# A change to a kernel

A Trainium2 kernel in raw Bass. Each change is traced through the code before it is run; then its result is given, and at the end why.

## The inputs

From the reference program:

~~~python
D_MODEL = 1024
BATCH = 1
SEQ = 512
DEPTH = 2
N_MIXERS = 2
N_GLA_LAYERS = (DEPTH + 1) // 2
N_SWA_LAYERS = DEPTH // 2
GLA_HEADS = 4
GLA_DK = D_MODEL // 2
GLA_DV = D_MODEL
GLA_HK = GLA_DK // GLA_HEADS
GLA_HV = GLA_DV // GLA_HEADS
GLA_GATE_RANK = 16
GLA_GATE_NORMALIZER = 16.0
GLA_CHUNK = 64
GLA_IN = 2 * GLA_DK + 2 * GLA_DV + GLA_GATE_RANK
SWA_HEAD_DIM = 64
SWA_Q_HEADS = D_MODEL // SWA_HEAD_DIM
SWA_GROUP = 8
SWA_KV_HEADS = SWA_Q_HEADS // SWA_GROUP
SWA_WINDOW = 128
SWA_BLOCK = SWA_WINDOW
SWA_IN = (SWA_Q_HEADS + 2 * SWA_KV_HEADS) * SWA_HEAD_DIM
D_FF = 4 * D_MODEL
NORM_EPS = 1e-6
POOL_WINDOWS = (2, 4, 8, 16)
POOL_GROUP = D_MODEL // 8
POOL_WIDTH = POOL_GROUP * len(POOL_WINDOWS)
SSM_D_INNER = D_MODEL
SSM_HEAD_DIM = 64
SSM_HEADS = SSM_D_INNER // SSM_HEAD_DIM
SSM_GROUPS = 2
SSM_STATE = 128
SSM_CONV = 4
SSM_CHUNK = 128
SSM_CONV_DIM = SSM_D_INNER + 2 * SSM_GROUPS * SSM_STATE
EVEN_IN = POOL_WIDTH + SSM_D_INNER + SSM_CONV_DIM + SSM_HEADS
def setup_inputs(seed=0):
    out = dict(first_inputs(seed))
    for name, value in second_inputs(seed + 1).items():
        if name != "x":
            out[name + "_2"] = value
    return out
def setup_inputs(seed=0):
    import zlib
    import numpy as np
    out = dict(_drawn_inputs(seed))
    spreads = {}
    factors = {'gla_b_gate_up': 8.0,
     'swa_sinks': 7.274,
     'pool_scale_2': 3.714,
     'conv_b_2': 8.0,
     'd_skip_2': 8.0,
     'ssm_norm_w_2': 4.522,
     'q_norm_w_2': 8.0,
     'kv_norm_w_2': 5.023,
     'fgate_b_2': 29.944}
    for name, (base, spread) in spreads.items():
        noise = np.random.default_rng([zlib.crc32(name.encode()), seed]).standard_normal(out[name].shape)
        drawn = base * np.exp(spread * noise) if base else spread * noise
        out[name] = __import__('jax').numpy.asarray(drawn.astype(out[name].dtype))
    for name, factor in factors.items():
        out[name] = (out[name] * factor).astype(out[name].dtype)
    return out
~~~

## The kernel

This version passes the check below. Parts that the changes do not touch are left out, as marked.

~~~python
from contextlib import ExitStack
import numpy as np
import concourse.bass as bass
from concourse import mybir
F32 = mybir.dt.float32
F32R = mybir.dt.float32r
U32 = mybir.dt.uint32
BF16 = mybir.dt.bfloat16
ALU = mybir.AluOpType
ACT = mybir.ActivationFunctionType
AX = mybir.AxisListType.X
P = 128
T = 512
NT = 4
D = 1024
NEG = -1.0e30
ALPHA = 4.0 ** 0.25
NS = 6
# ... lines 19 to 25 stand in the diff
R_BG, R_GN, R_BV, R_SINK, R_DTB, R_ALOG, R_DSK, R_FB = 0, 512, 768, 896, 912, 928, 944, 960
NR_ = 968
def shape_constants():
# ... lines 29 to 59 left out
        self.sem, self.link = sem, link
        self.ops, self.n, self.seen = [], 0, {}
    def wait(self, *producers):
        for p in producers:
            if p is None:
                continue
            if isinstance(p, list):
                self.wait(*p)
                continue
            sem, value = p
            if self.seen.get(sem.name, 0) < value:
                self.seen[sem.name] = value
                self.ops.append((0, sem, value))
    def do(self, ins, *producers, sig=True, free=False):
        self.wait(*producers)
        if self.link and self.n and not free:
            self.wait((self.sem, self.n))
        if sig:
            self.n += 1
            self.ops.append((1, ins, self.sem, 1))
            return (self.sem, self.n)
        self.ops.append((1, ins, None, 0))
    def dma(self, out, in_, sem, *producers):
        self.wait(*producers)
        self.ops.append((1, lambda e, out=out, in_=in_: e.dma_start(out, in_), sem, 16))
# ... lines 85 to 92 left out
def program(nc, d, out):
    with ExitStack() as ctx:
# ... lines 95 to 108 left out
        X = sb("X", [P, NT, D])
        Y = sb("Y", [P, NT, D])
        TB = sb("TB", [P, 2, D])
# ... lines 112 to 118 left out
        CK = sb("CK", [P, NCONST])
        VC = sb("VC", [P, NV])
        ROWS = sb("ROWS", [P, NR_])
        ST = sb("ST", [P, 256])
        JUNK = sb("JUNK", [P, D])
        SM = sb("SM", [P, 3, 4, 8])
        NSINK = sb("NSINK", [P, 16])
        MB = sb("MB", [P, 7 * P], BF16)
        gb_off = base[0]
        GB = sb("GB", [P, 3, D])
# ... lines 129 to 131 left out
        PS = [ctx.enter_context(nc.psum_tensor(f"PS{i}", [P, 512], F32)) for i in range(8)]
# ... lines 133 to 141 left out
        IDENT = CK[:, C_ID:C_ID + P]
        TRIB = CK[:, C_TRIB:C_TRIB + P]
# ... lines 144 to 147 left out
        SWAM = CK[:, C_SWA:C_SWA + 2 * P]
# ... lines 149 to 153 left out
        gQ = take("Q", [P, 4, T])
        gK = take("K", [P, 4, T])
        gKI = take("KI", [P, 4, T])
        gKE = take("KE", [P, NT, 4, P])
        gLA = take("LA", [P, NT, T])
        gG = take("G", [P, NT, D])
        gS = take("S", [P, 2, 4, 256])
        gAT = take("AT", [P, 2, 4, P])
        gGLR = take("GLR", [P, NT, 16])
        gGLT = JUNK[0:16, T:2 * T]
        gWG = take("WG", [16, T])
        gBL = take("BL", [P, 2, 4, 8])
# ... lines 166 to 175 left out
        eCV = take("CV", [P, 4, T])
# ... lines 177 to 208 left out
        def emission(stream):
# ... lines 210 to 213 left out
            sp = Queue(qsem["sp"], False)
            found = []
            nsem = [0]
            def load(q, pieces, *producers):
                s = sem(f"ld{nsem[0]}")
                nsem[0] += 1
                for o, i in pieces:
                    q.dma(o, i, s, *producers)
                return (s, 16 * len(pieces))
            def row(ap, n):
                return ap.rearrange("(o n) -> o n", o=1).broadcast_to((P, n))
            bf = [None] * 8
            conv_tok, used = {}, {}
            def wdma(i):
                if i >= len(stream):
                    return
                src = stream[i]
                for c, w, ap in src:
                    dst = WS[:, i % NS, c:c + w]
                    if len(ap.shape) == 3:
                        dst = dst.rearrange("p (a b) -> p a b", a=ap.shape[1])
                    sp.dma(dst, ap, wsem[i % NS], conv_tok.get(i - NS))
                wtot[i] = wtot.get(i - NS, 0) + 16 * len(src)
            def prep_act(i):
# ... lines 238 to 241 left out
                conv_tok[i] = [act.do(lambda e: e.activation(WH[:, s, 0:w], WS[:, s, 0:w], ACT.Copy),
                                      (wsem[s], wtot[i]), used.get(i - NS), free=True)]
            def prep_pool(i):
# ... lines 245 to 251 left out
                wdma(i + NS)
            def prep(i):
# ... lines 254 to 260 stand in the diff
                    w = max(c + n for c, n, _ in found[i])
                    return i, w, (w + mw - 1) // mw if kind == "F" else NT
# ... lines 263 to 280 left out
                if head is not None:
                    n0 = HEAD
                    slots = []
                    for hf in range(2):
                        for kc in range(HEAD):
# ... lines 286 to 290 left out
                            pe.wait(conv_tok.get(i), ready[kc][hf])
                            ms = range(nb) if kind == "F" else (2 * hf, 2 * hf + 1)
                            for m in ms:
                                if kc == 0:
                                    pe.wait(bf[banks[m]])
                                tok = three(i, w, kc, m, hf == 1 and m == ms[-1],
                                            slice(256 * hf, 256 * hf + 256) if kind == "F" else slice(0, T))
                            if hf == 1:
                                used[i] = tok
# ... lines 300 to 306 stand in the diff
                    for m in range(nb):
                        if kc == 0:
                            pe.wait(bf[banks[m]])
# ... lines 310 to 314 left out
                if on_token is not None:
                    slots = [slot(kc) for kc in range(n1, nk)]
                    for m in range(NT):
                        for q, (i, w, _) in enumerate(slots):
                            pe.wait(conv_tok.get(i), ready[n1 + q])
                            if n1 + q == 0:
                                pe.wait(bf[banks[m]])
# ... lines 322 to 329 left out
            def run(steps, fills):
                k = 0
                while True:
                    try:
                        next(steps)
                    except StopIteration as stop:
                        return stop.value
                    if k in fills:
                        fills[k]()
                    k += 1
            def gemm(*a, **k):
                steps = gemm_steps(*a, **k)
                while True:
                    try:
                        next(steps)
                    except StopIteration as stop:
                        return stop.value
            def cols(w, c0, n, rows=None):
                def src(kc):
                    return [(0, n, w[kc * P:(kc + 1) * P, c0:c0 + n])]
                return src
# ... lines 351 to 378 left out
            AHL = [(AH[:, k, :], AL[:, k, :]) for k in range(8)]
            def rstd(dst, src, n, eps, scale, *producers):
                a = dve.do(lambda e: e.tensor_scalar(src, src, scale, eps, ALU.mult, ALU.add), *producers)
                return pool.do(lambda e: e.tensor_tensor(dst, src, CK[:, C_PW:C_PW + n], ALU.pow), a)
# ... lines 383 to 404 stand in the diff
                hs = slice(256 * half, 256 * half + 256)
                for j in range(4):
                    b = banks[j]
                    pe.wait(bf[b])
                    for c in range(2):
                        for t in range(2):
                            pe.wait(toks[2 * half + t])
# ... lines 412 to 418 left out
                    else:
                        ks = (2 * j, 2 * j + 1)
                        ps = [PS[b][:, 256 * c:256 * c + 256] for c in range(2)]
                        a = [act.do(lambda e, k=k, p=ps[c]: e.activation(AH[:, k, hs], p, ACT.Copy, scale=vcol(gain + k)),
                                    tok, free, tvc, free=True) for c, k in enumerate(ks)]
# ... lines 424 to 429 left out
                    yield
            def drain(steps):
# ... lines 432 to 438 stand in the diff
                return dve.do(lambda e: e.tensor_scalar(o, i, 1.0 / D, 1e-6, ALU.mult, ALU.add), *producers, free=True)
            def norm_in(t, xt):
                return sumsq(X[:, t, :], JUNK[:, :], stc(5, t), xt)
            def norm_mid(t, tok):
                return pow_(stc(7, t), stc(6, t), ms_eps(stc(6, t), stc(5, t), tok))
            def norm_out(t, tok):
                return dve.do(lambda e: e.tensor_scalar(Y[:, t, :], X[:, t, :], stc(7, t), None, ALU.mult), tok, free=True)
            def y_tile(t, kc):
                return Y[:, t, kc * P:(kc + 1) * P]
            def x_tile(t, kc):
# ... lines 449 to 462 stand in the diff
                xn = list(xt)
                def put(t, cg, b, tok):
                    o, w = Y[:, t, cg * 512:(cg + 1) * 512], w_row[:, cg * 512:(cg + 1) * 512]
                    dst = stc(cg, t)
# ... lines 467 to 491 left out
                def V(t):
                    if gain is not None:
                        p2[t] = norm_mid(t, sq[t])
# ... lines 495 to 501 stand in the diff
                fr = [[None, None] for _ in range(8)]
                banks = nextb()
                def on_token(m, tok):
                    A(m, tok)
                    if m == 0:
                        B(0), Q(0)
                    elif m == 1:
                        V(0), B(1), Q(1), C(0)
                    else:
                        V(1), C(1)
# ... lines 512 to 556 left out
                done = run(gemm_steps("T", wsrc(0), nk, xs, banks, ready), fills)
# ... lines 558 to 561 left out
                def on_token(m, tok):
                    if m > 0:
                        B(m - 1)
                    A(m, tok)
# ... lines 566 to 582 left out
            BA, BB = [0, 1, 2, 3], [4, 5, 6, 7]
            bset = [0]
            def nextb():
                bset[0] ^= 1
                return BA if bset[0] else BB
# ... lines 588 to 628 left out
            def swiglu(layer, ready, mid, xt, last=None):
# ... lines 630 to 634 left out
                for g0, g1 in ((0, 6), (6, 11)):
# ... lines 636 to 665 left out
                    for cg in range(2):
                        banks = nextb()
                        done = gemm("T", wsrc(cg), nk, xs, banks, hr)
                        hfree = done
                        for t in range(NT):
                            b = banks[t]
                            o = X[:, t, cg * 512:(cg + 1) * 512]
                            v = dve.do(lambda e, o=o, b=b: e.scalar_tensor_tensor(o, o, ALPHA, PS[b][:, :], ALU.mult,
# ... lines 674 to 856 stand in the diff
                n, ns, npt = len(units), 4, len(PTB)
                pd = [None] * n
                before = [(pe.sem, pe.n), (act.sem, act.n), (dve.sem, dve.n)]
# ... lines 860 to 881 left out
                for u in range(n + 8):
# ... lines 883 to 893 left out
                    if 0 <= v < n:
# ... lines 895 to 906 left out
                        if hs2 is G2["units"][-1]:
                            gs = G2["i"] % 3
                            dv = pd[v]
                            if G2["sink"] is not None:
                                dv = dve.do(lambda e, gs=gs: e.tensor_tensor(SM[:, gs, 2, :], SM[:, gs, 2, :],
# ... lines 912 to 930 left out
                    if u < n:
                        src = PS[b][:, 0:H * W]
                        S = SB_[:, k, 0:H * W]
# ... lines 934 to 980 left out
            def head_units(W):
                H = 512 // W
# ... lines 983 to 1012 left out
            def swa_group(t, kv):
                W = P if t == 0 else 2 * P
# ... lines 1015 to 1052 left out
            done = gemm("T", cols(w, 0, 512), 8, AHL, bA, ready, head=mid)
            U = TB[:, :, :].rearrange("p a (b n) -> p (a b) n", b=2)
            ut = []
            for t in range(NT):
                v = dve.do(lambda e, t=t, b=bA[t]: e.tensor_copy(U[:, t, :], PS[b][:, :]), done[t], (act.sem, act.n))
                bf[bA[t]] = [v]
                ut.append(v)
            cvf = [None] * 4
# ... lines 1061 to 1080 stand in the diff
                    tok = pe.do(lambda e, t=t: e.transpose(PS[b][:, t * P:(t + 1) * P], eCV[:, c % 4, t * P:(t + 1) * P],
                                                           IDENT), sig=(t == 3))
                cvf[c % 4] = tok
                v = dve.do(lambda e: e.tensor_copy(eXS[:, :, c * P:(c + 1) * P],
                                                   PS[b][:, :].rearrange("p (t n) -> p t n", t=NT)), tok, free=True)
                bf[b] = [v]
# ... lines 1087 to 1097 stand in the diff
            def dt_chain():
                b = bB[0]
                pe.wait(bf[b], tdt)
# ... lines 1101 to 1103 left out
                bias = ROWS[:, R_DTB:R_DTB + 16].rearrange("p (o e) -> p o e", o=1).broadcast_to((P, NT, 16))
# ... lines 1105 to 1143 left out
            def acs_rows():
                b = bB[0]
                pe.wait(bf[b], D_["acs"])
                for t in range(NT):
                    tok = pe.do(lambda e, t=t: e.transpose(PS[b][0:16, t * P:(t + 1) * P], DT[2][:, t, :], IDENT),
                                sig=(t == 3))
# ... lines 1150 to 1161 stand in the diff
                for t in range(NT):
                    zt[t][cg] = act.do(lambda e, t=t, b=banks[t]: e.activation(Y[:, t, cg * 512:(cg + 1) * 512],
                                                                              PS[b][:, :], ACT.Silu), done[t], xt,
# ... lines 1165 to 1171 stand in the diff
            xe = [[None] * 3 for _ in range(2)]
            def heads(ap):
                return ap.rearrange("p (e v) -> p e v", v=64)
# ... lines 1175 to 1287 left out
            for u in range(18):
# ... lines 1289 to 1307 left out
                if v >= 0:
                    k = v % 3
                    pe.wait(md[v], xst[v // 8])
                    for t in range(NT):
                        if v % 8 == 0:
                            pe.wait(bf[bB[t]])
# ... lines 1314 to 1318 left out
            tgb = load(act, [(GB[:, 0, :], row(d["ln_mix_g_2"][0], D)), (GB[:, 1, :], row(d["ln_mix_b_2"][0], D))],
                       (pool.sem, pool.n), (dve.sem, dve.n))
            xs = [(ePH[:, k, :], ePL[:, k, :]) for k in range(4)] + AHL
            fr = [[None, None] for _ in range(8)]
            free_s = [(pe.sem, pe.n), (dve.sem, dve.n)]
            def ssm_feat():
                for half in range(2):
                    drain(feat_half(y_tile, yn, half, bB, V_SN, fr, free_s))
            bset[0] = 0
            xt, ready, mid = ln_close(lambda cg: cols(d["even_w_out_2"][0], cg * 512, 512), 12, xs, pr + fr, ALPHA,
                                      GB[:, 0, :], GB[:, 1, :], tgb, xt, fills={3: ssm_feat})
            xt, ready, mid = swiglu(0, ready, mid, xt)
            w = d["odd_w_in_2"][0]
            hdone = (pe.sem, pe.n)
# ... lines 1333 to 1489 left out
        found, _ = emission([])
# ... lines 1491 to 1510 left out
    k_const, k_band, k_rope = shape_constants()
# ... lines 1512 to 1529 left out
~~~

## The check

Each version is built for the chip and then run in the instruction-level simulator with its race detector on. The run must end, and the outputs must be finite and agree with the reference within bounds. A version can fail by a data race, a semaphore race, a deadlock, NaN or inf, wrong values, a read of memory that it has not written, or a refusal by the build. The simulator fills memory that was never written with NaN and refuses most reads of bytes that still belong to an earlier tile. The race detector takes semaphore waits and drains, with what follows from them, as order. Queue order serves between TensorE's matmuls and transposes, except in the row-tile case below; on another engine it does not order a compute instruction's write after an earlier compute instruction's read, whatever the distance. It also counts as data races, when nothing orders them, two engines on one PSUM bank and 32-partition quadrant, reads included; two matmuls from different row tiles of one tiling mode into one bank and quadrant; and two Pool instructions in which different Q7 cores both read or both write the same 16 partitions, the cores being counted from each operand's start partition. A wait on an engine's compute instruction covers its earlier compute instructions. Most reads of SBUF or PSUM bytes last written under another tensor's name are refused, padding included.

## Change 1, to the kernel above

~~~diff
--- before.py
+++ after.py
@@ -19,7 +19,7 @@
 HEAD = 6
 TAIL = 6
 RW = 512
-C_ID, C_TRIB, C_TRI, C_ONE, C_NEGM, C_NEGC, C_SWA, C_PW = 0, 128, 256, 384, 512, 640, 768, 1024
+C_ID, C_PW, C_TRIB, C_TRI, C_ONE, C_NEGM, C_NEGC, C_SWA = 0, 128, 144, 272, 400, 528, 656, 784
 NCONST = 1040
 V_MIXPRE, V_MLPPRE, V_BQ, V_BK, V_PSC, V_CW, V_CB, V_SN, V_QN, V_KN = 0, 16, 32, 40, 42, 46, 94, 106, 114, 118
 NV = 120
@@ -254,7 +254,7 @@
                 prep_act(i)
                 prep_pool(i)
             wtot = {}
-            def gemm_steps(kind, src, nk, xs, banks, ready, mw=P, head=None, on_token=None, finish=None):
+            def gemm_steps(kind, src, nk, xs, banks, ready, mw=P, head=None, on_token=None, finish=None, tail=None):
                 def slot(kc):
                     i = len(found)
                     found.append(src(kc))
@@ -300,7 +300,7 @@
                                 prep(i + NS)
                     yield
                 if on_token is not None:
-                    n1 = max(n0, nk - TAIL)
+                    n1 = max(n0, nk - (tail or TAIL))
                 for kc in range(n0, n1):
                     i, w, nb = slot(kc)
                     pe.wait(conv_tok.get(i), ready[kc])
@@ -383,22 +383,23 @@
             def sumsq(src, junk, dst, *producers):
                 return act.do(lambda e: e.activation(junk, src, ACT.Square, accum_out=dst), *producers)
             free_a = None
-            tx = [load(sp, [(X[:, t, :], d["x"][0, t * P:(t + 1) * P, :])]) for t in range(NT)]
-            tk = load(act, [(CK[:, :], d["k_const"])])
+            def load_x(t):
+                return load(sp, [(X[:, t, :], d["x"][0, t * P:(t + 1) * P, :])])
+            tx = [load_x(0), load_x(1)]
+            tki = load(act, [(CK[:, 0:C_PW + 16], d["k_const"][:, 0:C_PW + 16])])
             vr = TB[0:NV, 0, 0:P]
-            tv = load(sp, [(vr, d["k_vecs"])])
+            tv = load(act, [(vr, d["k_vecs"])])
+            for i in range(4):
+                wdma(i)
+            tx += [load_x(2), load_x(3)]
+            for i in range(4, NS):
+                wdma(i)
+            tk = load(act, [(CK[:, C_PW + 16:], d["k_const"][:, C_PW + 16:])])
             tr = load(act, [(ROWS[:, :], row(d["k_rows"], NR_))])
             twg = load(act, [(gWG[:, :], d["gla_w_gate_up"][0, :, :])])
-            for i in range(NS):
-                wdma(i)
-            tvt = pe.do(lambda e: e.transpose(PS[0][:, 0:NV], vr, CK[0:NV, C_ID:C_ID + NV]), tv, tk)
+            tvt = pe.do(lambda e: e.transpose(PS[0][:, 0:NV], vr, CK[0:NV, C_ID:C_ID + NV]), tv, tki)
             tvc = dve.do(lambda e: e.tensor_copy(VC[:, :], PS[0][:, 0:NV]), tvt)
             bf[0] = [tvc]
-            for i in range(NS):
-                prep(i)
-            act.do(lambda e: e.activation(MB[:, 0:2 * P], SWAM, ACT.Copy), tk)
-            tmb = act.do(lambda e: e.activation(MB[:, 2 * P:3 * P], IDENT, ACT.Copy), tk)
-            tns = dve.do(lambda e: e.tensor_scalar(NSINK[:, :], ROWS[:, R_SINK:R_SINK + 16], -1.0, None, ALU.mult), tr)
             def vcol(c):
                 return VC[:, c:c + 1]
             def feat_half(src, toks, half, banks, gain, ready, free):
@@ -432,7 +433,7 @@
                 for _ in steps:
                     pass
             def pow_(o, i, *producers):
-                return pool.do(lambda e: e.tensor_tensor(o, i, CK[:, C_PW:C_PW + 1], ALU.pow), *producers, tk)
+                return pool.do(lambda e: e.tensor_tensor(o, i, CK[:, C_PW:C_PW + 1], ALU.pow), *producers, tki)
             def stc(k, t):
                 return ST[:, 96 + 4 * k + t:97 + 4 * k + t]
             def ms_eps(o, i, *producers):
@@ -449,14 +450,17 @@
                 return X[:, t, kc * P:(kc + 1) * P]
             def first_norm(xt, gain):
                 toks = [None] * NT
-                for t in range(NT):
-                    a = norm_in(t, xt[t])
-                    toks[t] = norm_out(t, norm_mid(t, a))
+                def tile(t):
+                    toks[t] = norm_out(t, norm_mid(t, norm_in(t, xt[t])))
+                tile(0), tile(1)
+                for i in range(NS):
+                    prep(i)
                 ready = [[None, None] for _ in range(8)]
                 banks = nextb()
                 drain(feat_half(y_tile, toks, 0, banks, gain, ready, None))
+                tile(2), tile(3)
                 return ready, lambda: drain(feat_half(y_tile, toks, 1, banks, gain, ready, None))
-            def rms_close(wsrc, nk, xs, ready, other, w_row, wtok, xt, gain, free=None):
+            def rms_close(wsrc, nk, xs, ready, other, w_row, wtok, xt, gain, free=None, mid=None):
                 yw = [[None, None] for _ in range(NT)]
                 e0, p1, xn, sq, p2, hn = ([None] * NT for _ in range(6))
                 tb = [None] * NT
@@ -495,7 +499,7 @@
                 def C(t):
                     hn[t] = norm_out(t, p2[t]) if gain is not None else xn[t]
                 banks = nextb()
-                done = gemm("T", wsrc(0), nk, xs, banks, ready)
+                done = gemm("T", wsrc(0), nk, xs, banks, ready, head=mid)
                 for t in range(NT):
                     a = put(t, 0, banks[t], done[t])
                     e0[t] = ms_eps(stc(2, t), stc(0, t), a)
@@ -674,183 +678,209 @@
                                                                                  ALU.add), done[t], ot[t], free=True)
                             bf[b] = [v]
                             ot[t] = [ot[t], v]
-            free_s = None
             ready, mid = first_norm(tx, V_MIXPRE)
             w = d["gla_w_in"][0]
-            banks = nextb()
-            tok = gemm("F", cols(w, 0, 512), 8, AHL, banks, ready, head=mid)
-            qt = []
+            gA = nextb()
+            gB = nextb()
+            done = gemm("F", cols(w, 0, 512), 8, AHL, gA, ready, head=mid)
+            act.do(lambda e: e.activation(MB[:, 0:2 * P], SWAM, ACT.Copy), tk)
+            tmb = act.do(lambda e: e.activation(MB[:, 2 * P:3 * P], IDENT, ACT.Copy), tki)
+            tns = dve.do(lambda e: e.tensor_scalar(NSINK[:, :], ROWS[:, R_SINK:R_SINK + 16], -1.0, None, ALU.mult), tr)
+            tgb = load(act, [(GB[:, 0, :], row(d["ln_mix_post"][0], D)), (GB[:, 1, :], row(d["ln_mlp_post"][0], D))])
+            tz = pool.do(lambda e: e.memset(gAT[:, :, :, :], 0.0))
+            qt, kt, kx, ke, vt = [], [], [], [], []
             for h in range(4):
-                v = dve.do(lambda e, h=h, b=banks[h]: e.tensor_scalar(gQ[:, h, :], PS[b][:, :], 128.0 ** -0.5, None,
-                                                                      ALU.mult), tok)
-                bf[banks[h]] = [v]
+                v = dve.do(lambda e, h=h: e.tensor_scalar(gQ[:, h, :], PS[gA[h]][:, :], 128.0 ** -0.5, None, ALU.mult),
+                           done[h])
+                bf[gA[h]] = [v]
                 qt.append(v)
-            banks = nextb()
-            tok = gemm("T", cols(w, 3072, 16), 8, AHL, banks, ready)
-            lr = []
-            for t in range(NT):
-                v = dve.do(lambda e, t=t, b=banks[t]: e.tensor_copy(gGLR[:, t, :], PS[b][:, 0:16]), tok)
-                bf[banks[t]] = [v]
-                lr.append(v)
-            banks = nextb()
-            tok = gemm("F", cols(w, 512, 512), 8, AHL, banks, ready)
-            kt = []
+            def rsrc(kc):
+                r = slice(kc * P, (kc + 1) * P)
+                return [(0, 16, w[r, 3072:3088]), (16, 112, w[r, 0:112])]
+            done = gemm("F", rsrc, 8, AHL, [gB[0]], ready)
+            tgl = dve.do(lambda e: e.tensor_copy(gGLT, PS[gB[0]][0:16, :]), done[0])
+            bf[gB[0]] = [tgl]
+            la, lz = [None] * NT, [None] * NT
+            def gate_in(t):
+                b = gA[t]
+                tok = pe.do(lambda e: e.matmul(PS[b][:, :], gGLT[:, t * P:(t + 1) * P], gWG[:, :], start=True, stop=True),
+                            tgl, twg, bf[b])
+                la[t] = dve.do(lambda e: e.tensor_tensor(gLA[:, t, :], PS[b][:, :], ROWS[:, R_BG:R_BG + 512], ALU.add), tok,
+                               tr)
+                bf[b] = [la[t]]
+            def gate_act(f, **k):
+                for t in range(NT):
+                    src = gLA if f == ACT.Abs else gKI
+                    lz[t] = act.do(lambda e, t=t: e.activation(gKI[:, t, :], src[:, t, :], f, **k), la[t], lz[t], free=True)
+                    if f == ACT.Ln:
+                        la[t] = dve.do(lambda e, t=t: e.scalar_tensor_tensor(gLA[:, t, :], gLA[:, t, :], 0.0, gKI[:, t, :],
+                                                                             ALU.min, ALU.subtract), lz[t])
+            gC = gB[1:] + gB[:1]
+            done = run(gemm_steps("F", cols(w, 512, 512), 8, AHL, gC, ready),
+                       {2: lambda: (gate_in(0), gate_in(1)), 3: lambda: (gate_in(2), gate_in(3)),
+                        4: lambda: gate_act(ACT.Abs), 5: lambda: gate_act(ACT.Exp, scale=-1.0),
+                        6: lambda: gate_act(ACT.Ln, bias=1.0)})
             for h in range(4):
-                v = dve.do(lambda e, h=h, b=banks[h]: e.tensor_copy(gK[:, h, :], PS[b][:, :]), tok)
-                bf[banks[h]] = [v]
+                v = act.do(lambda e, h=h: e.activation(gK[:, h, :], PS[gC[h]][:, :], ACT.Copy), done[h], free=True)
+                bf[gC[h]] = [v]
                 kt.append(v)
-            vt = []
-            for cg in range(2):
-                banks = nextb()
-                tok = gemm("T", cols(w, 1024 + cg * 512, 512), 8, AHL, banks, ready)
+            gE = [TB[:, j // 2, (j % 2) * 512:(j % 2) * 512 + 512] for j in range(4)]
+            ef = [tvc] * 4
+            bl = []
+            def decays(h):
+                b = gB[h]
+                pe.wait(bf[b], la, tk)
                 for t in range(NT):
-                    v = dve.do(lambda e, t=t, cg=cg, b=banks[t]: e.tensor_copy(Y[:, t, cg * 512:(cg + 1) * 512],
-                                                                               PS[b][:, :]), tok)
+                    tok = pe.do(lambda e, t=t: e.matmul(PS[b][:, t * P:(t + 1) * P], gLA[:, t, h * P:(h + 1) * P], TRIB,
+                                                        start=True, stop=True), sig=(t == 3))
+                b3 = PS[b][:, :].rearrange("p (n c) -> p n c", c=64)
+                j = [(3 * h + k) % 4 for k in range(3)]
+                a0 = act.do(lambda e: e.activation(gE[j[0]], PS[b][:, :], ACT.Exp, scale=1.0 / 16), tok, ef[j[0]], free=True)
+                a1 = act.do(lambda e: e.activation(gE[j[1]], PS[b][:, :], ACT.Exp, scale=-1.0 / 16), tok, ef[j[1]], free=True)
+                v = dve.do(lambda e: e.tensor_copy(gBL[:, 0, h, :], b3[:, :, 63]), a1, free=True)
+                v = dve.do(lambda e: e.tensor_tensor(
+                    gE[j[2]].rearrange("p (n c) -> p n c", c=64),
+                    gBL[:, 0, h, :].rearrange("p (n o) -> p n o", o=1).broadcast_to((P, 8, 64)), b3, ALU.subtract), v,
+                    ef[j[2]], free=True)
+                bf[b] = [v]
+                bl.append(v)
+                a2 = act.do(lambda e: e.activation(gE[j[2]], gE[j[2]], ACT.Exp, scale=1.0 / 16), v, free=True)
+                q = pool.do(lambda e: e.tensor_tensor(gQ[:, h, :], gQ[:, h, :], gE[j[0]], ALU.mult), a0, qt[h], free=True)
+                kx.append([q, dve.do(lambda e: e.tensor_tensor(gKI[:, h, :], gK[:, h, :], gE[j[1]], ALU.mult), a1, kt[h], la,
+                                     free=True)])
+                ke.append(dve.do(lambda e: e.tensor_tensor(gK[:, h, :], gK[:, h, :], gE[j[2]], ALU.mult), a2, kx[h], free=True))
+                ef[j[0]], ef[j[1]], ef[j[2]] = q, kx[h], ke[h]
+            def v_evac(cg, banks, done):
+                for t in range(NT):
+                    v = act.do(lambda e, t=t: e.activation(Y[:, t, cg * 512:(cg + 1) * 512], PS[banks[t]][:, :], ACT.Copy),
+                               done[t], free=True)
                     bf[banks[t]] = [v]
                     vt.append(v)
-            gt = [[] for _ in range(NT)]
-            for cg in range(2):
-                banks = nextb()
-                tok = gemm("T", cols(w, 2048 + cg * 512, 512), 8, AHL, banks, ready)
-                free_a = tok
-                for t in range(NT):
-                    o = gG[:, t, cg * 512:(cg + 1) * 512]
-                    a = act.do(lambda e, o=o, b=banks[t]: e.activation(o, PS[b][:, :], ACT.Silu), tok)
-                    bf[banks[t]] = [a]
-                    gn = ROWS[:, R_GN:R_GN + 256].rearrange("p (o v) -> p o v", o=1).broadcast_to((P, 2, 256))
-                    o3 = o.rearrange("p (h v) -> p h v", h=2)
-                    gt[t].append(pool.do(lambda e, o3=o3, gn=gn: e.tensor_tensor(o3, o3, gn, ALU.mult), a, tr))
+            done = run(gemm_steps("T", cols(w, 1024, 512), 8, AHL, gA, ready),
+                       {3: lambda: decays(0), 4: lambda: decays(1), 6: lambda: decays(2), 7: lambda: decays(3)})
+            v_evac(0, gA, done)
+            tket = [None] * NT
+            def end_keys(t):
+                b = gA[t]
+                pe.wait(bf[b], ke)
+                for h in range(4):
+                    tok = pe.do(lambda e, h=h: e.transpose(PS[b][:, h * P:(h + 1) * P], gK[:, h, t * P:(t + 1) * P], IDENT),
+                                sig=(h == 3))
+                tket[t] = dve.do(lambda e: e.tensor_copy(gKE[:, t, :, :].rearrange("p h a -> p (h a)"), PS[b][:, :]), tok,
+                                 free=True)
+                bf[b] = [tket[t]]
+            done = run(gemm_steps("T", cols(w, 1536, 512), 8, AHL, gB, ready),
+                       {4: lambda: end_keys(0), 5: lambda: end_keys(1), 6: lambda: end_keys(2), 7: lambda: end_keys(3)})
+            tdec = act.do(lambda e: e.activation(gBL[:, 1, :, :], gBL[:, 0, :, :], ACT.Exp, scale=1.0 / 16), bl)
+            v_evac(1, gB, done)
+            sready, inter = [None] * 9, [None] * 9
+            trib_u = TRIB.bitcast(U32).rearrange("p (o c) -> p o c", o=1).broadcast_to((P, 4, P))
+            att, at_free, od = [None] * NT, [None, None], [None] * NT
+            ob = [gB[3], gB[3], gB[0], gB[0]]
+            def scores(t):
+                ts, k, b = slice(t * P, (t + 1) * P), t % 2, gB[0]
+                pe.wait(bf[b], kx)
+                for h in range(4):
+                    tok = pe.do(lambda e, h=h: e.matmul(PS[b][:, h * P:(h + 1) * P], gKI[:, h, ts], gQ[:, h, ts],
+                                                        start=True, stop=True), sig=(h == 3))
+                att[t] = dve.do(lambda e: e.copy_predicated(gAT[:, k, :, :], trib_u,
+                                                            PS[b][:, :].rearrange("p (h c) -> p h c", h=4)),
+                                tok, tz, at_free[k], free=True)
+                bf[b] = [att[t]]
+            def state(n):
+                t, rs_ = n // 2, slice(64 * (n % 2), 64 * (n % 2) + 64)
+                for h in range(4):
+                    b = gB[1 + h // 2]
+                    if h % 2 == 0:
+                        pe.wait(bf[b], tket[t], vt)
+                    tok = pe.do(lambda e, h=h, b=b: e.matmul(PS[b][:, (h % 2) * 256:(h % 2) * 256 + 256], gKE[rs_, t, h, :],
+                                                             Y[rs_, t, h * 256:(h + 1) * 256], start=True, stop=True),
+                                sig=(h % 2 == 1))
+                    if h % 2 == 1:
+                        for hh in (h - 1, h):
+                            o = gS[:, (n + 1) % 2, hh, :]
+                            pin = PS[b][:, (hh % 2) * 256:(hh % 2) * 256 + 256]
+                            if n == 0:
+                                v = dve.do(lambda e, o=o, pin=pin: e.tensor_copy(o, pin), tok, free=True)
+                            else:
+                                v = dve.do(lambda e, o=o, pin=pin, hh=hh: e.scalar_tensor_tensor(
+                                    o, gS[:, n % 2, hh, :], gBL[:, 1, hh, n:n + 1], pin, ALU.mult, ALU.add), tok, tdec,
+                                    inter[n - 1], sready[n], free=True)
+                        bf[b] = [v]
+                sready[n + 1] = v
+            def outputs(t):
+                k = t % 2
+                for h in range(4):
+                    b, oc = ob[h], slice((h % 2) * 256, (h % 2) * 256 + 256)
+                    if h % 2 == 0:
+                        pe.wait(bf[b])
+                    pe.do(lambda e, b=b, oc=oc, h=h: e.matmul(PS[b][:, oc], gAT[:, k, h, :], Y[:, t, h * 256:(h + 1) * 256],
+                                                              start=True, stop=False, skip_group_check=True), att[t], vt,
+                          sig=False)
+                    for cc in range(2):
+                        nn = 2 * t + cc
+                        if nn > 0:
+                            tok = pe.do(lambda e, b=b, oc=oc, h=h, nn=nn, cc=cc: e.matmul(
+                                PS[b][64 * cc:64 * cc + 64, oc], gQ[:, h, nn * 64:nn * 64 + 64], gS[:, nn % 2, h, :],
+                                start=False, stop=True, skip_group_check=True), sready[nn])
+                inter[2 * t] = inter[2 * t + 1] = at_free[k] = tok
+            def normed(t):
+                tok = (pe.sem, pe.n)
+                gn = ROWS[:, R_GN:R_GN + 256]
+                for h in range(4):
+                    b, oc = ob[h], slice((h % 2) * 256, (h % 2) * 256 + 256)
+                    a = act.do(lambda e, b=b, oc=oc, h=h: e.activation(JUNK[:, 0:256], PS[b][:, oc], ACT.Square,
+                                                                       accum_out=ST[:, 80 + h:81 + h]), tok)
+                r = rstd(ST[:, 84:88], ST[:, 80:84], 4, 1e-6, 1.0 / 256, a, tki)
+                for h in range(4):
+                    b, oc = ob[h], slice((h % 2) * 256, (h % 2) * 256 + 256)
+                    v = dve.do(lambda e, b=b, oc=oc, h=h: e.scalar_tensor_tensor(
+                        Y[:, t, h * 256:(h + 1) * 256], PS[b][:, oc], ST[:, 84 + h:85 + h], gn, ALU.mult, ALU.mult), r, tr,
+                        free=True)
+                    bf[b] = [v]
+                od[t] = v
+            def chunk_a(t):
+                return lambda: (scores(t), state(2 * t))
+            def chunk_b(t):
+                return lambda: outputs(t)
+            def chunk_c(t):
+                return lambda: (state(2 * t + 1), normed(t))
+            gt = [[None, None] for _ in range(NT)]
+            def gated(t, cg, tok):
+                o = gG[:, t, cg * 512:(cg + 1) * 512]
+                a = act.do(lambda e: e.activation(o, PS[gA[t]][:, :], ACT.Silu), tok, free=True)
+                bf[gA[t]] = [a]
+                gt[t][cg] = a
+            def product(t, cg):
+                o, y = gG[:, t, cg * 512:(cg + 1) * 512], Y[:, t, cg * 512:(cg + 1) * 512]
+                gt[t][cg] = dve.do(lambda e: e.tensor_tensor(o, o, y, ALU.mult), gt[t][cg], od[t], free=True)
+            done = run(gemm_steps("T", cols(w, 2048, 512), 8, AHL, gA, ready),
+                       {0: chunk_a(0), 1: chunk_b(0), 2: chunk_c(0), 3: chunk_a(1), 4: chunk_b(1), 5: chunk_c(1),
+                        7: chunk_a(2)})
             for t in range(NT):
-                tok = pe.do(lambda e, t=t: e.transpose(PS[0][0:16, t * P:(t + 1) * P], gGLR[:, t, :], IDENT), lr[t],
-                            bf[0])
-            v = dve.do(lambda e: e.tensor_copy(gGLT, PS[0][0:16, :]), tok)
-            bf[0] = [v]
-            la = []
-            for t in range(NT):
-                tok = pe.do(lambda e, t=t: e.matmul(PS[1 + t][:, :], gGLT[:, t * P:(t + 1) * P], gWG[:, :], start=True,
-                                                    stop=True), v, twg, bf[1 + t])
-                la.append(dve.do(lambda e, t=t: e.tensor_tensor(gLA[:, t, :], PS[1 + t][:, :], ROWS[:, R_BG:R_BG + 512],
-                                                               ALU.add), tok, tr))
-                bf[1 + t] = [la[-1]]
-            gLAf = gLA[:, :, :].rearrange("p t n -> p (t n)")
-            gKIf = gKI[:, :, :].rearrange("p t n -> p (t n)")
-            a = act.do(lambda e: e.activation(gKIf, gLAf, ACT.Abs), la)
-            a = act.do(lambda e: e.activation(gKIf, gKIf, ACT.Exp, scale=-1.0), a)
-            a = act.do(lambda e: e.activation(gKIf, gKIf, ACT.Ln, bias=1.0), a)
-            lat = dve.do(lambda e: e.scalar_tensor_tensor(gLAf, gLAf, 0.0, gKIf, ALU.min, ALU.subtract), a)
-            kd = []
-            for h in range(4):
-                for t in range(NT):
-                    tok = pe.do(lambda e, t=t, h=h: e.matmul(PS[h][:, t * P:(t + 1) * P], gLA[:, t, h * P:(h + 1) * P],
-                                                             TRIB, start=True, stop=True), lat, bf[h])
-                b3 = PS[h][:, :].rearrange("p (n c) -> p n c", c=64)
-                E = [TB[:, 0, 0:512], TB[:, 0, 512:1024], TB[:, 1, 0:512]]
-                a = act.do(lambda e, h=h, E=E: e.activation(E[0], PS[h][:, :], ACT.Exp, scale=1.0 / 16), tok,
-                           (dve.sem, dve.n))
-                v = dve.do(lambda e, h=h, E=E: e.tensor_tensor(gQ[:, h, :], gQ[:, h, :], E[0], ALU.mult), a, qt[h])
-                a = act.do(lambda e, h=h, E=E: e.activation(E[1], PS[h][:, :], ACT.Exp, scale=-1.0 / 16))
-                v = dve.do(lambda e, h=h, E=E: e.tensor_tensor(gKI[:, h, :], gK[:, h, :], E[1], ALU.mult), a, kt[h])
-                v = dve.do(lambda e, h=h, b3=b3: e.tensor_copy(gBL[:, 0, h, :], b3[:, :, 63]), a)
-                v = dve.do(lambda e, h=h, b3=b3, E=E: e.tensor_tensor(
-                    E[2].rearrange("p (n c) -> p n c", c=64),
-                    gBL[:, 0, h, :].rearrange("p (n o) -> p n o", o=1).broadcast_to((P, 8, 64)), b3, ALU.subtract), v)
-                bf[h] = [v]
-                a = act.do(lambda e, E=E: e.activation(E[2], E[2], ACT.Exp, scale=1.0 / 16), v)
-                v = dve.do(lambda e, h=h, E=E: e.tensor_tensor(gK[:, h, :], gK[:, h, :], E[2], ALU.mult), a)
-                kd.append(v)
-            a = act.do(lambda e: e.activation(gBL[:, 1, :, :], gBL[:, 0, :, :], ACT.Exp, scale=1.0 / 16), kd)
-            tdec = a
-            tket = []
-            for t in range(NT):
-                b = 4 + t
-                for h in range(4):
-                    tok = pe.do(lambda e, t=t, h=h, b=b: e.transpose(PS[b][:, h * P:(h + 1) * P],
-                                                                     gK[:, h, t * P:(t + 1) * P], IDENT), kd, bf[b])
-                v = dve.do(lambda e, t=t, b=b: e.tensor_copy(gKE[:, t, :, :].rearrange("p h a -> p (h a)"),
-                                                             PS[b][:, :]), tok)
-                bf[b] = [v]
-                tket.append(v)
-            tz = pool.do(lambda e: e.memset(gAT[:, :, :, :], 0.0))
-            sready = [None] * 9
-            inter_done = [None] * 9
-            trib_u = TRIB.bitcast(U32).rearrange("p (o c) -> p o c", o=1).broadcast_to((P, 4, P))
-            at_free = [None, None]
-            gn_done = []
-            for t in range(NT):
-                ts = slice(t * P, (t + 1) * P)
-                k = t % 2
-                pe.wait(bf[0])
-                for h in range(4):
-                    tok = pe.do(lambda e, h=h, ts=ts: e.matmul(PS[0][:, h * P:(h + 1) * P], gKI[:, h, ts], gQ[:, h, ts],
-                                                               start=True, stop=True), kd, sig=(h == 3))
-                vatt = dve.do(lambda e, k=k: e.copy_predicated(gAT[:, k, :, :], trib_u,
-                                                               PS[0][:, :].rearrange("p (h c) -> p h c", h=4)),
-                              tok, tz, at_free[k])
-                bf[0] = [vatt]
-                for c in range(2):
-                    n = 2 * t + c
-                    rs_ = slice(64 * c, 64 * c + 64)
-                    for h in range(4):
-                        b = 1 + 2 * c + h // 2
-                        if h % 2 == 0:
-                            pe.wait(bf[b])
-                        tok = pe.do(lambda e, t=t, h=h, b=b, rs_=rs_: e.matmul(
-                            PS[b][:, (h % 2) * 256:(h % 2) * 256 + 256], gKE[rs_, t, h, :],
-                            Y[rs_, t, h * 256:(h + 1) * 256], start=True, stop=True), tket[t], vt, sig=(h % 2 == 1))
-                        if h % 2 == 1:
-                            for hh in (h - 1, h):
-                                o = gS[:, (n + 1) % 2, hh, :]
-                                pin = PS[b][:, (hh % 2) * 256:(hh % 2) * 256 + 256]
-                                if n == 0:
-                                    v = dve.do(lambda e, o=o, pin=pin: e.tensor_copy(o, pin), tok)
-                                else:
-                                    v = dve.do(lambda e, o=o, pin=pin, n=n, hh=hh: e.scalar_tensor_tensor(
-                                        o, gS[:, n % 2, hh, :], gBL[:, 1, hh, n:n + 1], pin, ALU.mult, ALU.add), tok,
-                                        tdec, inter_done[n - 1])
-                            bf[b] = [v]
-                    sready[n + 1] = v
-                    if c == 0:
-                        pass
-                    inter_done[n] = None
-                    if c == 0:
-                        for h in range(4):
-                            b = 5 + h // 2
-                            oc = slice((h % 2) * 256, (h % 2) * 256 + 256)
-                            if h % 2 == 0:
-                                pe.wait(bf[b])
-                            pe.do(lambda e, b=b, oc=oc, k=k, h=h, t=t: e.matmul(
-                                PS[b][:, oc], gAT[:, k, h, :], Y[:, t, h * 256:(h + 1) * 256], start=True, stop=False,
-                                skip_group_check=True), vatt, vt, sig=False)
-                            for cc in range(2):
-                                nn = 2 * t + cc
-                                if nn == 0:
-                                    continue
-                                tok = pe.do(lambda e, b=b, oc=oc, h=h, nn=nn, cc=cc: e.matmul(
-                                    PS[b][64 * cc:64 * cc + 64, oc], gQ[:, h, nn * 64:nn * 64 + 64], gS[:, nn % 2, h, :],
-                                    start=False, stop=True, skip_group_check=True), sready[nn] if cc == 0 else None,
-                                    sready[2 * t + 1])
-                        inter_done[2 * t] = tok
-                        at_free[k] = tok
-                        otok = tok
-                inter_done[2 * t + 1] = otok
-                for h in range(4):
-                    b = 5 + h // 2
-                    oc = slice((h % 2) * 256, (h % 2) * 256 + 256)
-                    a = act.do(lambda e, b=b, oc=oc, h=h: e.activation(JUNK[:, 0:256], PS[b][:, oc], ACT.Square,
-                                                                       accum_out=ST[:, 80 + h:81 + h]), otok)
-                r = rstd(ST[:, 84:88], ST[:, 80:84], 4, 1e-6, 1.0 / 256, a, tk)
-                for h in range(4):
-                    b = 5 + h // 2
-                    oc = slice((h % 2) * 256, (h % 2) * 256 + 256)
-                    o = gG[:, t, h * 256:(h + 1) * 256]
-                    v = dve.do(lambda e, b=b, oc=oc, h=h, o=o: e.scalar_tensor_tensor(
-                        o, PS[b][:, oc], ST[:, 84 + h:85 + h], o, ALU.mult, ALU.mult), r, gt[t])
-                    bf[b] = [v]
-                gn_done.append(v)
-            ready, _ = to_feat(lambda t, kc: gG[:, t, kc * P:(kc + 1) * P], gn_done, AHL, None, free_a)
-            tgb = load(act, [(GB[:, 0, :], row(d["ln_mix_post"][0], D)), (GB[:, 1, :], row(d["ln_mlp_post"][0], D))])
+                gated(t, 0, done[t])
+            fr = [[None, None] for _ in range(8)]
+            def g_tile(t, kc):
+                return gG[:, t, kc * P:(kc + 1) * P]
+            def on_token(m, tok):
+                if m == 0:
+                    for t in range(NT):
+                        product(t, 0)
+                gated(m, 1, tok)
+                product(m, 1)
+            def finish(tok, preps):
+                gated(3, 1, tok)
+                product(3, 1)
+                for i in preps:
+                    prep(i)
+                drain(feat_half(g_tile, gt, 0, gB, None, fr, [tok]))
+            run(gemm_steps("T", cols(w, 2560, 512), 8, AHL, gA, ready, on_token=on_token, finish=finish, tail=2),
+                {0: chunk_b(2), 1: chunk_c(2), 2: chunk_a(3), 4: chunk_b(3), 5: chunk_c(3)})
+            ready = fr
+            mid = lambda: drain(feat_half(g_tile, gt, 1, gB, None, fr, None))
+            bset[0] = 0
             xt, ready, mid = rms_close(lambda cg: cols(d["gla_w_out"][0], cg * 512, 512), 8, AHL, ready, None, GB[:, 0, :],
-                                       tgb, tx, V_MLPPRE)
+                                       tgb, tx, V_MLPPRE, mid=mid)
             xt, ready, mid = mlp_relu2(0, ready, mid, GB[:, 1, :], tgb, xt, V_MIXPRE + 8)
             def attention(groups, SB_, PTB, free):
                 units = [(G, hs) for G in groups for hs in G["units"]]
@@ -1061,20 +1091,25 @@
             cva = [None] * 12
             xst = [[], []]
             def conv(g, banks, done):
-                for m in range(4):
+                sums_ = [None] * 4
+                def taps(m):
                     c, b = 4 * g + m, banks[m]
                     acc = eCV[:, m, :]
-                    v = act.do(lambda e, b=b, c=c, acc=acc: e.activation(acc, PS[b][:, :], ACT.Identity,
-                                                                        bias=vcol(V_CB + c), scale=vcol(V_CW + 36 + c)),
-                               done[m], cvf[m], tvc, free=True)
+                    v = act.do(lambda e: e.activation(acc, PS[b][:, :], ACT.Identity, bias=vcol(V_CB + c),
+                                                      scale=vcol(V_CW + 36 + c)), done[m], cvf[m], tvc, free=True)
                     for j in range(1, 4):
-                        v = dve.do(lambda e, b=b, j=j, acc=acc, c=c: e.scalar_tensor_tensor(
+                        v = dve.do(lambda e, j=j: e.scalar_tensor_tensor(
                             acc[:, j:T], PS[b][:, 0:T - j], vcol(V_CW + 12 * (3 - j) + c), acc[:, j:T], ALU.mult,
                             ALU.add), v, free=True)
                     bf[b] = [v]
+                    sums_[m] = v
+                def silu(m):
+                    c = 4 * g + m
+                    acc = eCV[:, m, :]
                     dst = eBC[:, c - 8, :] if c >= 8 else acc
-                    cva[c] = act.do(lambda e, dst=dst, acc=acc: e.activation(dst, acc, ACT.Silu), v, free=True)
-                    cvf[m] = cva[c]
+                    cvf[m] = cva[c] = act.do(lambda e: e.activation(dst, acc, ACT.Silu), sums_[m], free=True)
+                return [lambda: taps(0), lambda: (taps(1), silu(0)), lambda: (taps(2), silu(1)), lambda: (taps(3), silu(2)),
+                        lambda: silu(3)]
             def xs_tokens(c, b):
                 pe.wait(bf[b], cva[c])
                 for t in range(NT):
@@ -1087,11 +1122,11 @@
                 xst[c // 4].append(v)
             bB = nextb()
             done = gemm("F", cols(w, 2560, 512), 8, AHL, bB, ready)
-            conv(2, bB, done)
+            c2 = conv(2, bB, done)
             def dsrc(kc):
                 r = slice(kc * P, (kc + 1) * P)
                 return [(0, 16, w[r, 3072:3088]), (16, 112, w[r, 1536:1648])]
-            done = gemm("F", dsrc, 8, AHL, [bA[0]], ready)
+            done = run(gemm_steps("F", dsrc, 8, AHL, [bA[0]], ready), {0: c2[0], 4: c2[1], 7: c2[2]})
             tdt = dve.do(lambda e: e.tensor_copy(eAT[:, :], PS[bA[0]][0:16, :]), done[0], free=True)
             bf[bA[0]] = [tdt]
             D_ = {}
@@ -1150,12 +1185,12 @@
                 D_["at"] = dve.do(lambda e: e.tensor_copy(eAT[:, :], PS[b][0:16, :]), tok)
                 bf[b] = [D_["at"]]
             b0 = bA[1:] + bA[:1]
-            done = run(gemm_steps("F", cols(w, 1536, 512), 8, AHL, b0, ready), {2: dt_chain, 4: b_tokens, 7: sums})
-            conv(0, b0, done)
+            done = run(gemm_steps("F", cols(w, 1536, 512), 8, AHL, b0, ready), {0: c2[3], 1: c2[4], 3: dt_chain, 4: b_tokens, 7: sums})
+            c0 = conv(0, b0, done)
             done = run(gemm_steps("F", cols(w, 2048, 512), 8, AHL, bB, ready),
-                       {5: lambda: (xs_tokens(0, b0[0]), xs_tokens(1, b0[1])),
+                       {0: c0[0], 1: c0[1], 2: c0[2], 3: c0[3], 4: c0[4], 5: lambda: (xs_tokens(0, b0[0]), xs_tokens(1, b0[1])),
                         6: lambda: (xs_tokens(2, b0[2]), xs_tokens(3, b0[3]))})
-            conv(1, bB, done)
+            c1 = conv(1, bB, done)
             zt = [[None, None] for _ in range(NT)]
             def z_cols(cg, banks, fills):
                 done = run(gemm_steps("T", cols(w, 512 + cg * 512, 512), 8, AHL, banks, ready), fills)
@@ -1165,7 +1200,7 @@
                                        free=True)
                     bf[banks[t]] = [zt[t][cg]]
                 return done
-            z_cols(0, bA, {5: lambda: (xs_tokens(4, bB[0]), xs_tokens(5, bB[1])),
+            z_cols(0, bA, {0: c1[0], 1: c1[1], 2: c1[2], 3: c1[3], 4: c1[4], 5: lambda: (xs_tokens(4, bB[0]), xs_tokens(5, bB[1])),
                            6: lambda: (xs_tokens(6, bB[2]), xs_tokens(7, bB[3])), 7: acs_rows})
             ACC = [eACC0, eACC1]
             acct = [[None] * NT for _ in range(2)]
~~~

### Trace

1. The hunks in order.
 - Constants: `C_PW` moves to 128; `C_TRIB` to `C_SWA` move to 144..784; `NCONST` stays 1040.
 - `gemm_steps`: new `tail`, `n1 = max(n0, nk - (tail or TAIL))`.
 - Loads: X in two parts, CK in two parts (`tki`, `tk`), vectors on the ACT queue.
 - `pow_`, `first_norm`: `tki`, preps moved, tiles 2 and 3 after half 0.
 - `rms_close`: new `mid`, passed as `head=mid`.
 - GLA block rewritten: banks `gA`, `gB`; buffers TB, gKI, gAT, gS, Y, gG, ST; `bset[0] = 0`.
 - `conv`: returns closures, run as fills.

2. Constants. 0+128=128, +16=144, then five blocks of 128 reach 784, plus 256 gives 1040. `CK[:, 0:C_PW + 16]` is 0..143 and the second load 144..1039. IDENT and the powers wait `tki`; TRIB and SWAM wait `tk` (`pe.wait(bf[b], la, tk)`, the MB copy). `rstd` is passed `tki`. No byte is unloaded, provided the omitted table builder uses the names.

3. TB. `vr` sits in TB and `gE` reuses TB. Can an Exp overwrite the vectors before the transpose reads them? `ef = [tvc] * 4`, and `tvc` waits on that transpose. For h=0 the slots are 0,1,2; h=1: 3,0,1; h=3: 1,2,3. Slot 0 at h=1 waits `q` of h=0, slot 1 waits `kx[0]`. Closed by `ef`.

4. Gate. `rsrc` gives 16+112=128 columns, one block, bank `gB[0]`. `tgl` writes JUNK[0:16, 512:1024]; the squares of `first_norm` wrote JUNK earlier, and they precede through `norm_mid`, `norm_out`, the transposes and `done[0]`. `gate_act`: Abs waits `la[t]`, Exp and Ln wait `lz[t]`, the final DVE op waits Ln. In `decays`, gKI is rewritten only after all of `la`. Covered.

5. State. For n=0 gS slot 1 is written; n=1 writes slot 0 after `inter[0]` and `sready[1]`; n=7 writes slot 0 after `inter[6]`, `sready[7]`. Could the 64-row tiles collide in `gB[1]`? `state(0)` uses rows 0:64, `state(1)` rows 64:128, in one bank. The second waits `bf[b]`, a DVE read that itself waited on the first, so they are ordered.

6. Outputs share `gB[0]` with scores. `outputs` waits `bf[gB[0]]`, which is `att[t]`; the next `scores` waits the last DVE of `normed`. The page on PSUM in the Trainium skill says a first matmul clears bits over the bank; head 2 completes its adds before head 3 starts, so its data survives. `normed` overwrites Y[:, t] after `tok = (pe.sem, pe.n)`, which follows `state(2t+1)`, the last reader of that V tile. Good.

7. Tail. With nk=8, `tail=2` gives n1=6, so fills 0..5 run, and `chunk_c(3)` at 5 sets `od[3]` before any `product`. `finish` handles token tile 3, matching `on_token` for 0..2 as used elsewhere. Its half 0 transposes `gt[0]`, `gt[1]` through `gB`, with `[tok]` guarding AH. This part is sound on the printed lines.

8. Banks of `rms_close`. `bset = [0]` at the start of emission. `nextb` does `bset[0] ^= 1` and `return BA if bset[0] else BB`. The call in `first_norm` makes bset 1 and returns BA=[0,1,2,3]. `gA = nextb()` makes it 0: BB=[4,5,6,7]. `gB = nextb()` makes it 1: BA=[0,1,2,3]. No other call is printed up to `bset[0] = 0`. In `rms_close`, `banks = nextb()` then gives bset 1, so BA=[0,1,2,3], which is exactly `gB`.

9. Does that matter? `mid = lambda: drain(feat_half(g_tile, gt, 1, gB, None, fr, None))` transposes half 1 through banks 0..3, and it is passed as `head=mid` to a "T" gemm over banks 0..3. In the head loop, `ms = range(nb) if kind == "F" else (2 * hf, 2 * hf + 1)`: hf=0 runs kc 0..5 into banks 0 and 1, needing only `ready[kc][0]`. hf=1 needs `ready[kc][1]`, which only `mid` fills. The call of `head` is in the omitted lines 286 to 290; the split into halves and the name `mid` place it between the two.

10. Follow banks 0 and 1. hf=0 waits `bf[0]`, `bf[1]` (half 0 evacuations) at kc 0 and leaves six of eight products pending. `mid` then does `pe.wait(bf[b])`; `bf[0]` has not been updated by the gemm, so the wait passes at once, and the transposes for j=0 and j=1 land on the partial sums. hf=1 goes to banks 2 and 3 and begins at kc 0 after `bf[2]`, `bf[3]`, so those are right. Then kc 6 and 7 write into banks 0 and 1, which now hold transposed gated features. Token tiles 0 and 1 of the first 512 output columns lose products 0..5.

11. Is it a race first? Transposes and matmuls are both TensorE, in queue order. The evacuations of banks 0 and 1 yield `ready[0..3][1]`, which hf=1 waits before kc 6 adds there. So the accesses look ordered and the data merely wrong. The values are finite: features and partial sums. `rms_close` normalises them, which does not undo the loss. The passing `first_norm` pairing keeps mid and gemm on opposite sets (BA against BB), which shows the clash is particular to this call.

12. Conv closures. `c2` runs at fills 0, 4, 7, then 0, 1; `b_tokens` at 4 follows `c2[4]`. `c0` finishes at 4 and `xs_tokens` starts at 5; the next gemm on each bank waits the `bf` entry set by that bank's last reader. `cvf[m]` guards eCV reuse. Those hold.

13. Forecast: the bank clash in step 10 is met on every schedule if `head` runs between the halves, as the half-wise waits imply. It leads to finite wrong values in 256 tokens. A group check that objects to the transposes into an open accumulation is a smaller possibility, since `skip_group_check` exists; a race is less likely because of the `ready` waits.

Verdict before the run: it gives wrong values (chance of passing: 14 in 100).

### Result

The version failed with a data race.

~~~text
PsumBankConflict: PSUM bank conflict (core 0): Activation READ(PS0) and the earlier PE WRITE(PS0) both use PSUM bank 0, partitions 0-31, and nothing orders them: the earlier instruction is PE instruction #898 and engine Activation is only synchronized with PE instructions through #883.
Prior Instruction I-1202 :  PE Matmult out=[dt.float32@PS0_set:[[512, 128], [1, 512]]] in=[dt.float32r@WH_55_set+512:[[3072, 128], [1, 512]], dt.float32r@AL_53_set+2560:[[4096, 128], [1, 128]]] start_tensor_calc=False stop_tensor_calc=False tile_size=(128, 128) tile_position=(0, 0) 
Current Instruction I-13935 : ACT Activation wait:S[q_pe]>=148 out=[dt.float32r@AH_52_set+256:[[4096, 128], [512, 2], [1, 256]]] in=[dt.float32@PS0_set:[[512, 128], [1, 512]], 0, 1, 0] func=ActivationFunctionType.Copy  update:S[q_act]++1
~~~

## Trying a fix

Steps 8 to 10 found it. I-13935 evacuates `mid`'s j=0 transposes (PS0 to AH+256); I-1202, PE #898, is the kc 5 product (AL+2560). From #883, 12 transposes and 3 products give 898, so `mid` likely runs before kc 5. `gA` separates the banks without shifting later `nextb` calls.

~~~diff
--- before.py
+++ after.py
@@ -878,5 +878,5 @@
                 {0: chunk_b(2), 1: chunk_c(2), 2: chunk_a(3), 4: chunk_b(3), 5: chunk_c(3)})
             ready = fr
-            mid = lambda: drain(feat_half(g_tile, gt, 1, gB, None, fr, None))
+            mid = lambda: drain(feat_half(g_tile, gt, 1, gA, None, fr, None))
             bset[0] = 0
             xt, ready, mid = rms_close(lambda cg: cols(d["gla_w_out"][0], cg * 512, 512), 8, AHL, ready, None, GB[:, 0, :],
~~~

With `bset[0] = 0` the output gemm takes banks 0 to 3, while `mid` now uses 4 to 7. Their last readers, the `gated` Silu evacuations, are in `bf`, which the transposes wait for, and the new evacuations replace those entries before the second column group uses the banks. No space is added. The remaining risk is a later fault in the closing stage, the feed-forward part or the conv fills, hidden by this early stop. Chance of passing: 82 in 100.

The patched version passed the check.

The pass confirms that separate banks for `mid` and the output gemm cure the fault, though no chip ran the patched version. It keeps the change and gives up no printed overlap. The call of `head` is left out, but the message puts the kc 5 product (#898) after `mid`'s j=0 transposes (through #883). That all of `mid` runs before kc 5 is inferred from the count. "Steps 8 to 10 found it" needs a limit: step 9 puts `mid` between the halves, and step 10 builds on that.

## Why change 1 failed

`pe.wait(bf[banks[m]])` stands under `if kc == 0`, so the later first-half products of that gemm do not wait for a bank's new reader. Before the change this `rms_close` gemm had no `head` that could add one. On a chip, the Trainium skill's PSUM page says, a TensorE write meeting a ScalarE read in one bank and quadrant raises `PSUM_COLLISION` and can spoil data; the transposes also overwrite partial sums.

The trace in hindsight. Steps 8 and 9 found the shared bank set. Step 9 went wrong in placing `mid` "between the two" halves, since PE #898, a first-half product, comes after #883, and step 11 built on that: "hf=1 waits before kc 6 adds there. So the accesses look ordered". The conflicting product belongs to the first half. Apart from its weights (`conv_tok.get(i)`), it waits only for `ready[kc][0]`, which concerns half 0.

The printed waits showed that, with a shared bank, the order rests on where `head` is called. Both placements should have been tried: the late one gives wrong values by step 10, the early one a race before any value is compared.

Step 10's count also changes: by the likely order, products 0 to 4 precede the transposes in banks 0 and 1, not 0 to 5. Step 13's "a race is less likely because of the `ready` waits" rests on the same misplacement and is refuted by the run. Wrong values remain a further consequence that no run reached.

To carry over. When a gemm gains an interleaved producer that uses PSUM, work out both bank sets through every toggle. If they overlap, check which later matmuls wait for the bank, not only the first one of the accumulation. Check also whether the bank already holds partial sums: a wait orders the accesses but does not save sums that the producer overwrites.
